# A change to a kernel

A Trainium2 kernel in raw Bass for eight cores. Each change is traced through the code before it is run; then its result is given, and at the end why.

## The inputs

From the reference program:

~~~python
D_MODEL = 1024
BATCH = 8
SEQ = 2048
DEPTH = 2
MIX_WIDTH = D_MODEL // 2
RET_HEADS = 4
RET_V_DIM = MIX_WIDTH // RET_HEADS
RET_QK_DIM = RET_V_DIM // 2
RET_CHUNK = 128
SC_WIDTH = MIX_WIDTH
SC_KERNEL = 3
CF_WIDTH = MIX_WIDTH
CF_KERNEL = 31
N_BRANCH = 3
D_FF = int(round(8 * D_MODEL / 3 / 256)) * 256
FFN_KERNEL = 3
ROPE_BASE = 10000.0
EPS = 1e-6
IN_SIZES = [RET_HEADS * RET_QK_DIM, RET_HEADS * RET_QK_DIM, MIX_WIDTH, MIX_WIDTH,
            SC_WIDTH, SC_WIDTH, SC_WIDTH, CF_WIDTH, CF_WIDTH, N_BRANCH * D_MODEL]
IN_WIDTH = sum(IN_SIZES)
def setup_inputs(seed: int = 0) -> dict:
    key = jax.random.key(seed)
    ks = jax.random.split(key, 20)
    f32 = jnp.float32
    def w(k, shape, fan_in):
        return jax.random.normal(k, shape, f32) * (fan_in ** -0.5)
    def gain(k, shape):
        return 1.0 + 0.02 * jax.random.normal(k, shape, f32)
    def small(k, shape):
        return 0.01 * jax.random.normal(k, shape, f32)
    L = DEPTH
    return {
        "x": jax.random.normal(ks[0], (BATCH, SEQ, D_MODEL), f32),
        "norm_mix_pre": gain(ks[1], (L, D_MODEL)),
        "norm_mix_post": gain(ks[2], (L, D_MODEL)),
        "norm_ffn_pre": gain(ks[3], (L, D_MODEL)),
        "norm_ffn_post": gain(ks[4], (L, D_MODEL)),
        "w_in": w(ks[5], (L, D_MODEL, IN_WIDTH), D_MODEL),
        "w_ret_out": w(ks[6], (L, MIX_WIDTH, D_MODEL), MIX_WIDTH),
        "sc_conv_w": w(ks[7], (L, SC_KERNEL, SC_WIDTH), SC_KERNEL),
        "w_sc_out": w(ks[8], (L, SC_WIDTH, D_MODEL), SC_WIDTH),
        "cf_conv_w": w(ks[9], (L, CF_KERNEL, CF_WIDTH), CF_KERNEL),
        "cf_conv_b": small(ks[10], (L, CF_WIDTH)),
        "cf_ln_g": gain(ks[11], (L, CF_WIDTH)),
        "cf_ln_b": small(ks[12], (L, CF_WIDTH)),
        "w_cf_out": w(ks[13], (L, CF_WIDTH, D_MODEL), CF_WIDTH),
        "w_o": w(ks[14], (L, D_MODEL, D_MODEL), D_MODEL),
        "w_up": w(ks[15], (L, D_MODEL, 2 * D_FF), D_MODEL),
        "ffn_conv_w": w(ks[16], (L, FFN_KERNEL, 2 * D_FF), FFN_KERNEL),
        "w_down": w(ks[17], (L, D_FF, D_MODEL), D_FF),
    }
~~~

## The kernel

This version passes the check below. Parts that the changes do not touch are left out, as marked.

~~~python
import numpy as np
import concourse.bass as bass
import concourse.mybir as mybir
from concourse.bass_utils import run_bass_kernel_spmd
F32 = mybir.dt.float32
BF16 = mybir.dt.bfloat16
AF = mybir.ActivationFunctionType
ALU = mybir.AluOpType
D = 1024
SEQ = 2048
NL = 2
NFF = 22
# ... lines 13 to 18 left out
C_ID, C_DM, C_XI, C_ZS, C_GC, C_DL = 0, 128, 640, 896, 1152, 1154
NCST = 1186
# ... lines 21 to 37 left out
def prep_layer_stream(inp, l):
# ... lines 39 to 44 left out
    for j in range(4):
        s = slice(j * 128, (j + 1) * 128)
# ... lines 47 to 51 left out
    for f in range(8):
        s = slice(f * 128, (f + 1) * 128)
# ... lines 54 to 60 left out
    for j in range(NFF):
        s = slice(j * 128, (j + 1) * 128)
# ... lines 63 to 90 left out
def make_consts():
    cst = np.zeros((128, NCST), np.float64)
    cst[:, C_ID:C_ID + 128] = np.eye(128)
    cst[:, C_DL:C_DL + 32] = np.tile(0.5 * np.eye(32), (4, 1))
# ... lines 95 to 97 left out
    for h in range(4):
        dm = np.where(c >= m, gam[h] ** np.maximum(c - m, 0), 0.0) * 0.125
        sl_ = [0, 2, 1, 3][h]
        cst[:, C_DM + sl_ * 128:C_DM + (sl_ + 1) * 128] = dm
        cst[:, C_ZS + h * 64:C_ZS + (h + 1) * 64] = (0.125 * gam[h] ** (127 - np.arange(128)))[:, None]
    p = np.arange(128)
    for ch in range(2):
        hh = ch * 2 + p // 64
        xi = gam[hh][:, None] ** (np.arange(128)[None, :] + 1.0)
        cst[:, C_XI + ch * 128:C_XI + (ch + 1) * 128] = xi
        cst[:, C_GC + ch] = gam[hh] ** 128
# ... lines 109 to 113 left out
    return cst.astype(np.float32), rope.astype(np.float32)
class Sem:
    def __init__(self, nc, name):
        self.name = name
        self.h = nc.alloc_semaphore(name=name)
        self.n = 0
        self.at = {}
    def inc(self, key, by=1):
        self.n += by
        self.at[key] = self.n
        return by
    def note(self, key):
        self.at[key] = self.n
    def count(self, key):
        return self.at.get(key, 0)
class Sketch:
    def wait_ge(self, *a):
        return self
    def then_inc(self, *a):
        return self
# ... lines 134 to 141 left out
    def wait_ge(self, sem, key):
        v = sem.count(key)
        if self.past.get(sem.name, 0) < v:
            self.past[sem.name] = v
            self.e.wait_ge(sem.h, v)
# ... lines 147 to 155 left out
    def take(self, key, sem, freed_key, n=1, at=None):
# ... lines 157 to 165 left out
def build():
# ... lines 167 to 172 left out
    cst_d = nc.dram_tensor("cst", [128, NCST], F32, kind="ExternalInput").ap()
# ... lines 174 to 178 left out
    CST = nc.alloc_sbuf_tensor("CST", [128, NCST], F32)
# ... lines 180 to 208 left out
    QT, KT, QXT = place(24, [2, 1024], BF16), place(28, [2, 1024], BF16), place(32, [2, 1024], BF16)
    ROPE = [place(66, [2, 512], F32), place(36, [2, 512], F32)]
    PR, PX = [place(40 + 4 * i, [2, 512], F32) for i in range(2)], [place(8 + 4 * i, [2, 512], F32) for i in range(2)]
# ... lines 212 to 237 left out
    top = 0
    for i, (s, name) in enumerate(stream):
        size = 2 * offs[name][1] * offs[name][2]
        if top + size > RING_B:
            top = 0
        lies.append((top, top + size))
        over.append(max([j for j in range(i) if lies[j][0] < top + size and lies[j][1] > top], default=-1))
        top += size
    def ring(s, name):
        lo, hi = lies[block_no[(s, name)]]
        return RING[:, lo // 2:hi // 2].rearrange("p (k n) -> p k n", n=offs[name][2])
    def before(s, i):
        return (s, i - 1) if i > 0 else (s - 2, 7)
    with nc.cleanup_on_exit():
        id_in, cst_in, pv_in, wd_in = Sem(nc, "id_in"), Sem(nc, "cst_in"), Sem(nc, "pv_in"), Sem(nc, "wd_in")
        gpost_in, gpre_in = Sem(nc, "gpost_in"), Sem(nc, "gpre_in")
        x_in = [Sem(nc, "x_in%d" % i) for i in range(8)]
        rope_in = [Sem(nc, "rope_in%d" % i) for i in range(2)]
        ring_in = [Sem(nc, "ring_in%d" % i) for i in range(8)]
        out_sent = [Sem(nc, "out_sent%d" % i) for i in range(8)]
        sh_in = [Sem(nc, "sh_in%d" % i) for i in range(4)]
        px_in = [Sem(nc, "px_in%d" % i) for i in range(2)]
        pre_mm, qk_mm, ret_mm, sc_mm = Sem(nc, "pre_mm"), Sem(nc, "qk_mm"), Sem(nc, "ret_mm"), Sem(nc, "sc_mm")
        cf_mm, ln_mm, mrg_mm, y_mm, up_mm = Sem(nc, "cf_mm"), Sem(nc, "ln_mm"), Sem(nc, "mrg_mm"), Sem(nc, "y_mm"), Sem(nc, "up_mm")
        pre_act, qk_act, ret_act, sc_act, cf_act = Sem(nc, "pre_act"), Sem(nc, "qk_act"), Sem(nc, "ret_act"), Sem(nc, "sc_act"), Sem(nc, "cf_act")
        ln_pool, ln_act, mrg_act, post_act, up_act = Sem(nc, "ln_pool"), Sem(nc, "ln_act"), Sem(nc, "mrg_act"), Sem(nc, "post_act"), Sem(nc, "up_act")
        cst_dve = Sem(nc, "cst_dve")
# ... lines 265 to 276 stand in the diff
        def pair(key):
            b = banks.at[key]
            return PS[:, b:b + 2, :].rearrange("p a b -> p (a b)")
        def bank_b(key):
            return PS[:, banks.at[key], :].bitcast(BF16)[:, 0:512]
        def bank_w(key):
            return PS[:, banks.at[key], :].bitcast(BF16)
        HS = [0, 2, 1, 3]
        def tensor_prog(pe):
            def block_ready(s, name):
                i = block_no[(s, name)]
                pe.wait_ge(ring_in[i % 8], i)
            def ht_ready(s, sub, t):
                pe.wait_ge(pre_act, (s, sub, t, "ht"))
            def transposes(s, sub, t, spare=None):
                k = (s, sub, t)
                if spare is None:
                    b, free = banks.take(("tr",) + k, pre_act, k + ("ht",))
                    pe.wait_ge(*free)
                else:
                    banks.at[("tr",) + k] = spare
                pe.wait_ge(pre_dve, k + ("hn",))
                for kc in range(8):
                    tr = pe.e.transpose(out=bank_w(("tr",) + k)[:, kc * 128:(kc + 1) * 128], in_=HN[sub][t % 2][:, kc * 128:(kc + 1) * 128],
                                        identity=IDB[:])
                tr.then_inc(pre_mm.h, pre_mm.inc(k))
            def qk(s, which, pt):
                W = ring(s, which)
                block_ready(s, which)
                ht_ready(s, "m", pt * 4 + 3)
                key = (s, which, pt)
# ... lines 308 to 315 left out
                if pt == 1:
                    qk_mm.note(("block", block_no[(s, which)]))
            def ret_vg(s, i):
                tok = slice(i * 128, (i + 1) * 128)
# ... lines 320 to 334 left out
            def ret_scores(s, i):
                tok = slice(i * 128, (i + 1) * 128)
# ... lines 337 to 340 left out
                for c in range(2):
                    t = pe.e.transpose(out=bank_b(("kt",) + k)[:, c * 128:(c + 1) * 128], in_=KT[:, c, tok], identity=IDB[:])
# ... lines 343 to 347 left out
                for h in range(4):
                    o = HS[h]
                    rows = slice((h % 2) * 64, (h % 2) * 64 + 64)
                    t = pe.e.matmul(bank(("s%d" % (o // 2),) + k)[:, (o % 2) * 128:(o % 2) * 128 + 128],
                                    lhsT=KT[rows, h // 2, tok], rhs=QT[rows, h // 2, tok], start=True, stop=True)
                t.then_inc(ret_mm.h, ret_mm.inc(k + ("s",)))
            def ret_out(s, i):
                l, hf = s % 2, s // 2
                n = hf * 8 + i
                tok = slice(i * 128, (i + 1) * 128)
# ... lines 358 to 365 left out
                for p in range(2):
# ... lines 367 to 369 left out
                    for h in (2 * p, 2 * p + 1):
                        cols = slice((h % 2) * 128, (h % 2) * 128 + 128)
                        t = pe.e.matmul(out[:, cols], lhsT=SMK[i % 2][:, HS[h] * 128:(HS[h] + 1) * 128],
# ... lines 373 to 384 left out
                b, free = banks.take(("at",) + k, ret_act, k + ("art",))
                pe.wait_ge(*free)
                pe.wait_ge(ret_dve, k + ("aa",))
                for k4 in range(4):
                    t = pe.e.transpose(out=bank_b(("at",) + k)[:, k4 * 128:(k4 + 1) * 128],
                                       in_=AA[i % 2][:, k4 * 128:(k4 + 1) * 128], identity=IDB[:])
                t.then_inc(ret_mm.h, ret_mm.inc(k + ("at",)))
            def ret(s):
                banks.size = 6
                for i in range(8):
                    ret_vg(s, i)
                    if i == 0:
                        cf_front(s, 0, 1)
                        cf_front(s, 1, 0)
                    ret_scores(s, i)
                    if i == 0:
                        qk(s, "k", 1)
                    elif i == 1:
                        qk(s, "q", 1)
                    if 1 <= i <= 5:
                        cf_front(s, (i + 2) // 2, i % 2)
                    elif i >= 6:
                        cf_conv(s, i - 6)
                    ret_out(s, i)
                    if i >= 1:
                        ret_tail(s, i - 1)
# ... lines 411 to 418 stand in the diff
                block_ready(s, "sc%d" % j)
                for pt in range(2):
                    for c in range(3):
                        key = (s, j, pt, c)
                        b, free = banks.take(("sc",) + key, sc_dve if c == 2 else sc_act, key)
                        pe.wait_ge(*free)
                        for kc in range(8):
                            t = pe.e.matmul(PS[:, b, :], lhsT=W[:, kc, c * 128:(c + 1) * 128],
                                            rhs=HT[:, kc, pt * 512:(pt + 1) * 512], start=kc == 0, stop=kc == 7)
                        t.then_inc(sc_mm.h, sc_mm.inc(key))
                sc_mm.note(("block", block_no[(s, "sc%d" % j)]))
            def sc_tail(s, j):
                for pt in range(2):
                    key = (s, j, pt, "u")
                    b, free = banks.take(("sc",) + key, sc_dve, key)
                    pe.wait_ge(*free)
                    pe.wait_ge(sc_dve, (s, j, 1, 2))
                    for t3 in range(3):
                        t = pe.e.matmul(PS[:, b, :], lhsT=DGS[j % 2][:, t3, :], rhs=PJ[j % 2][:, pt * 512 + t3:pt * 512 + t3 + 512],
                                        start=t3 == 0, stop=t3 == 2)
                    t.then_inc(sc_mm.h, sc_mm.inc(key))
            def sc(s):
                sc_front(s, 0)
                for j in range(4):
                    if j < 3:
                        sc_front(s, j + 1)
# ... lines 445 to 462 left out
            def cf_conv(s, j):
                for pt in range(2):
                    key = (s, j, pt, "u")
                    b, free = banks.take(("cf",) + key, cf_act, (s, j, pt, "csq"))
                    pe.wait_ge(*free)
                    pe.wait_ge(sh_in[j], s)
                    pe.wait_ge(cf_dve, (s, "wt", j))
                    for p in range(8):
                        for c in range(4):
                            t = pe.e.matmul(PS[c * 32:(c + 1) * 32, b, :], lhsT=WT[:, j, c * 8 + p, :],
                                            rhs=SH[j][:, c, pt * 512 + 4 * p:pt * 512 + 4 * p + 512], start=p == 0, stop=p == 7)
                    t.then_inc(cf_mm.h, cf_mm.inc(key))
# ... lines 475 to 485 left out
            def merge(s):
                AB = [ART, AST, ACFT]
                for f in range(8):
# ... lines 489 to 492 left out
                    for pt in range(2):
                        sl = slice(pt * 512, (pt + 1) * 512)
                        for br in range(3):
# ... lines 496 to 506 left out
                            elif br == 1:
# ... lines 508 to 576 left out
            def down(s):
                for t in range(8):
# ... lines 579 to 587 left out
                    for h, kc in order:
                        pe.wait_ge(up_pool, (s, max(kc, NFF - 2)))
# ... lines 590 to 614 left out
        def scalar_prog(act):
# ... lines 616 to 650 left out
            def qk(s, which, pt):
                key = (s, which, pt)
                b = banks.at[("qk",) + key]
                act.wait_ge(qk_mm, key)
                if pt == 1:
                    act.wait_ge(qk_dve, (s, "rope", which, 0))
                act.e.activation(out=PR[0 if which == "k" else 1], in_=PS[:, b:b + 2, :], func=AF.Copy).then_inc(qk_act.h, qk_act.inc(key))
# ... lines 658 to 695 left out
            def cf_conv(s, j):
                l = s % 2
                bias = PV[:, l, PV_CFB + j:PV_CFB + j + 1]
                act.wait_ge(pv_in, "pv")
                for pt in range(2):
                    key = (s, j, pt)
                    sl = slice(pt * 512, (pt + 1) * 512)
                    act.wait_ge(cf_mm, key + ("u",))
                    act.e.activation(out=CB[j][:, sl], in_=bank(("cf",) + key + ("u",)), func=AF.Identity, bias=bias
                                     ).then_inc(cf_act.h, cf_act.inc(key + ("cb",)))
                    act.e.activation(out=CSQ[j][:, sl], in_=bank(("cf",) + key + ("u",)), func=AF.Square, bias=bias
                                     ).then_inc(cf_act.h, cf_act.inc(key + ("csq",)))
# ... lines 708 to 716 left out
            def ln_silu(s, j):
                l = s % 2
                act.wait_ge(ln_pool, (s, j))
# ... lines 720 to 729 left out
            def up(s):
                l, hf = s % 2, s // 2
                for j in range(NFF):
                    for gv, col in ((0, PV_FGW), (1, PV_FVW)):
                        key = (s, j, gv)
                        act.wait_ge(up_mm, key)
                        act.wait_ge(up_pool, (s, j - 2))
# ... lines 737 to 744 left out
                square_x((0, "m", t))
                if 1 <= t <= 4:
                    evict((0, "m", t - 1))
            for s in range(NS):
                qk(s, "k", 0)
                if s == 0:
                    evict((s, "m", 4))
                qk(s, "q", 0)
                evict((s, "m", 6 if s > 0 else 5))
                cf_front(s, 0, 0)
                for t in range(7 if s > 0 else 6, 8):
                    evict((s, "m", t))
                for i in range(8):
                    ret_front(s, i)
                    if i == 0:
                        cf_front(s, 0, 1)
                        cf_front(s, 1, 0)
                        qk(s, "k", 1)
                    else:
                        ret_norm(s, i - 1)
                    if i == 1:
                        qk(s, "q", 1)
                    if 1 <= i <= 5:
                        cf_front(s, (i + 2) // 2, i % 2)
                    elif i >= 6:
                        cf_conv(s, i - 6)
                    if i >= 1:
# ... lines 772 to 779 stand in the diff
                for j in range(4):
                    if j < 3:
                        sc_front(s, j + 1)
                    ln_silu(s, j)
                merge(s)
                boundary(s, "f", LAG["m"])
                up(s)
                boundary(s + 1, "m", LAG["f"])
        def vector_prog(dve):
            def post_gain(k):
                s, sub, t = k
                dve.wait_ge(gpost_in, (s, sub))
                dve.wait_ge(y_mm, k)
                dve.wait_ge(post_act, k)
                dve.e.tensor_tensor(out=PN[sub][t % 2], in0=pair(("y",) + k), in1=GPOST[:], op=ALU.mult
                                    ).then_inc(post_dve.h, post_dve.inc(k + ("t",)))
            def post_add(k):
                s, sub, t = k
                dve.wait_ge(post_pool, k)
                dve.wait_ge(post_dve, k + ("t",))
                dve.e.scalar_tensor_tensor(out=X[:, t, :], in0=PN[sub][t % 2], scalar=NRM[:, 1, t:t + 1], in1=X[:, t, :],
                                           op0=ALU.mult, op1=ALU.add).then_inc(post_dve.h, post_dve.inc(k + ("x",)))
            def pre(k):
                s, sub, t = k
                dve.wait_ge(pre_pool, k)
                dve.wait_ge(gpre_in, (s, sub))
                dve.wait_ge(pre_mm, (s, sub, t - 2))
                dve.e.scalar_tensor_tensor(out=HN[sub][t % 2], in0=X[:, t, :], scalar=NRM[:, 3, t:t + 1], in1=GPRE[:],
                                           op0=ALU.mult, op1=ALU.mult).then_inc(pre_dve.h, pre_dve.inc(k + ("hn",)))
            def boundary(s, sub):
                for t in range(8):
                    post_gain((s, sub, t))
                    post_add((s, sub, t))
                    if s < NS and t >= 1:
                        pre((s, sub, t - 1))
                if s < NS:
                    pre((s, sub, 7))
            def cosine(s, which, pt):
                key = (s, which, pt)
                w = 0 if which == "k" else 1
                dve.wait_ge(rope_in[pt], s)
                dve.wait_ge(px_in[w], (s, pt))
                dve.e.tensor_tensor(out=PR[w], in0=PR[w], in1=ROPE[pt][:, 0, :].unsqueeze(1).to_broadcast([128, 2, 512]), op=ALU.mult
# ... lines 823 to 842 stand in the diff
                                    in0=QT[:, :, cols].rearrange("p c (r n) -> p c r n", n=128),
                                    in1=xi.unsqueeze(2).to_broadcast([128, 2, 4, 128]), op=ALU.mult
                                    ).then_inc(qk_dve.h, qk_dve.inc((s, "qx", pt)))
            def ret_front(s, i):
# ... lines 847 to 852 stand in the diff
                                    ).then_inc(ret_dve.h, ret_dve.inc(k + ("kz",)))
                dve.wait_ge(ret_mm, k + ("s",))
                dve.wait_ge(ret_mm, (s, i - 2, "o"))
                for ab in range(2):
                    dve.e.tensor_tensor(out=SMK[i % 2][:, ab * 256:(ab + 1) * 256], in0=bank(("s%d" % ab,) + k)[:, 0:256],
                                        in1=dmask[:, ab * 256:(ab + 1) * 256], op=ALU.mult
                                        ).then_inc(ret_dve.h, ret_dve.inc(k + ("sm%d" % ab,)))
            def ret_stats(s, i):
                k = (s, i)
                dve.wait_ge(ret_mm, k + ("o",))
                dve.wait_ge(ret_act, (s, i - 1, "on"))
                for h in range(4):
                    t = dve.e.bn_stats(out=SM[:, 40 + h * 6:46 + h * 6], in_=bank(("o",) + k)[:, h * 128:(h + 1) * 128])
                t.then_inc(ret_dve.h, ret_dve.inc(k + ("bst",)))
                dve.wait_ge(ret_dve, k + ("bst",))
                for h in range(4):
                    t = dve.e.bn_aggr(out=SM[:, 20 + h * 2:22 + h * 2], in_=SM[:, 40 + h * 6:46 + h * 6])
                t.then_inc(ret_dve.h, ret_dve.inc(k + ("mv",)))
            def ret_state(s, i):
                l, hf = s % 2, s // 2
                n = hf * 8 + i
                k = (s, i)
                if n < 15:
                    dve.wait_ge(ret_mm, k + ("kv",))
                    if i == 0:
                        dve.wait_ge(ret_dve, ("state", s))
                    else:
                        dve.wait_ge(ret_dve, (s, i - 1, "rb"))
                    for p in range(2):
                        for jj in range(2):
                            rows = slice(jj * 64, (jj + 1) * 64)
                            t = dve.e.scalar_tensor_tensor(
                                out=RS[rows, l, p, :], in0=RS[rows, l, p, :], scalar=CST[rows, C_GC + p:C_GC + p + 1],
                                in1=bank(("kv",) + k)[rows, p * 256 + jj * 128:p * 256 + (jj + 1) * 128], op0=ALU.mult, op1=ALU.add)
# ... lines 887 to 889 left out
                    for jj in range(2):
                        rows = slice(jj * 64, (jj + 1) * 64)
                        t = dve.e.tensor_copy(out=RB[rows, l, :, jj * 128:(jj + 1) * 128], in_=RS[rows, l])
                    t.then_inc(ret_dve.h, ret_dve.inc(k + ("rb",)))
            def ret_shift(s, i):
# ... lines 895 to 897 left out
                dve.wait_ge(ret_pool, k + ("rstd",))
                dve.e.scalar_tensor_tensor(out=SM[:, 12:16], in0=mv3[:, :, 0], scalar=-1.0, in1=SM[:, 4:8], op0=ALU.mult, op1=ALU.mult
                                           ).then_inc(ret_dve.h, ret_dve.inc(k + ("nmr",)))
            def ret_gate(s, i):
# ... lines 902 to 905 left out
                dve.e.tensor_tensor(out=AA[i % 2], in0=ON[i % 2], in1=SG[i % 2], op=ALU.mult).then_inc(ret_dve.h, ret_dve.inc(k + ("aa",)))
            def sc_front(s, j):
# ... lines 908 to 915 left out
                for t3 in range(3):
                    c = PV_SCW + j * 3 + t3
                    dve.e.tensor_scalar(out=DGS[j % 2][:, t3, :], in0=ident_f, scalar1=PV[:, l, c:c + 1], scalar2=None, op0=ALU.mult)
                for pt in range(2):
# ... lines 920 to 922 left out
                    dve.e.tensor_tensor(out=P[:, 2 + pt * 512:2 + (pt + 1) * 512], in0=bank(("sc",) + key + (2,)), in1=CX[pt], op=ALU.mult
# ... lines 924 to 926 left out
            def sc_tail(s, j):
                for pt in range(2):
# ... lines 929 to 931 left out
                    dve.e.tensor_tensor(out=AST[:, j, pt * 512:(pt + 1) * 512], in0=bank(("sc",) + key + ("u",)),
                                        in1=BJ[j % 2][:, pt * 512:(pt + 1) * 512], op=ALU.mult
                                        ).then_inc(sc_dve.h, sc_dve.inc(key + ("u",)))
            def cf_taps(s, first, last):
# ... lines 936 to 939 left out
                for j in range(first, last + 1):
                    w = PV[:, l, PV_CFW + j * 32:PV_CFW + (j + 1) * 32]
                    t = dve.e.tensor_tensor(out=WT[:, j], in0=CST[:, C_DL:C_DL + 32].unsqueeze(1).to_broadcast([128, 32, 32]),
                                            in1=w.unsqueeze(2).to_broadcast([128, 32, 32]), op=ALU.mult)
                t.then_inc(cf_dve.h, cf_dve.inc((s, "wt", last)))
            def cf_front(s, j, pt):
# ... lines 946 to 955 left out
                dve.e.scalar_tensor_tensor(out=G[:, j, 30 + pt * 512:30 + (pt + 1) * 512], in0=SB[pt], scalar=1.0, in1=bank(("cf",) + key + (0,)),
                                           op0=ALU.add, op1=ALU.mult).then_inc(cf_dve.h, cf_dve.inc(key))
# ... lines 958 to 970 left out
            def merge(s):
                for f in range(8):
                    for pt in range(2):
                        m = MM_[pt]
                        for br in range(3):
# ... lines 976 to 979 left out
                            dve.e.scalar_tensor_tensor(out=out, in0=SGM[br], scalar=1.0, in1=bank(("my",) + key), op0=ALU.add, op1=ALU.mult
# ... lines 981 to 984 left out
                            elif br == 2:
# ... lines 986 to 988 left out
            def halos(s):
# ... lines 990 to 994 left out
                dve.e.tensor_tensor(out=HC[:, :, :, 1], in0=h[:, :, :, 1], in1=w[:, :, :, 0], op=ALU.mult)
                dve.e.tensor_tensor(out=HC[:, :, :, 0], in0=h[:, :, :, 1], in1=w[:, :, :, 1], op=ALU.mult)
                dve.e.tensor_tensor(out=HCT[:], in0=h[:, :, :, 0], in1=w[:, :, :, 0], op=ALU.mult
# ... lines 998 to 1001 left out
            def up(s):
# ... lines 1003 to 1006 left out
                for j in range(NFF):
                    for gv, col in ((0, PV_FGW), (1, PV_FVW)):
                        key = (s, j, gv)
                        u, acc = pair(("up",) + key), ACC[j % 2][gv]
                        c = col + j * 3
                        dve.wait_ge(up_act, key)
                        dve.e.scalar_tensor_tensor(out=acc[:, 1:1024], in0=u[:, 0:1023], scalar=PV[:, l, c + 1:c + 2], in1=acc[:, 1:1024],
                                                   op0=ALU.mult, op1=ALU.add).then_inc(up_dve.h, up_dve.inc(key + (1,)))
                        dve.wait_ge(up_dve, key + (1,))
                        v = dve.e.scalar_tensor_tensor(out=acc[:, 2:1024], in0=u[:, 0:1022], scalar=PV[:, l, c:c + 1], in1=acc[:, 2:1024],
                                                       op0=ALU.mult, op1=ALU.add)
                        if hf == 1:
                            v.then_inc(up_dve.h, up_dve.inc(key + (0,)))
                            dve.wait_ge(up_dve, key + (0,))
                            v = dve.e.tensor_tensor(out=acc[:, 0:2], in0=acc[:, 0:2], in1=HC[:, gv, j, :], op=ALU.add)
                        v.then_inc(up_dve.h, up_dve.inc(key))
                up_dve.note(("halos", s))
            dve.e.memset(RS[:], 0.0)
            dve.e.memset(RB[:], 0.0).then_inc(ret_dve.h, ret_dve.inc(("state", 0)))
            ret_dve.note(("state", 1))
            dve.wait_ge(id_in, "id")
            dve.e.tensor_copy(out=IDB[:], in_=ident_f)
            dve.e.memset(ONEC[:], 1.0 / 512.0).then_inc(cst_dve.h, cst_dve.inc("idb"))
            for t in range(8):
                pre((0, "m", t))
            for s in range(NS):
                if s >= 2:
                    ret_dve.at[("state", s)] = ret_dve.count((s - 2, 7, "rb"))
                if s == 0:
# ... lines 1036 to 1051 stand in the diff
                        cf_front(s, (i + 2) // 2, i % 2)
                    ret_stats(s, i)
# ... lines 1054 to 1069 stand in the diff
                sc_front(s, 0)
                for j in range(4):
                    if j < 3:
                        sc_front(s, j + 1)
                    ln_center(s, j)
                    sc_tail(s, j)
                merge(s)
                boundary(s, "f")
                up(s)
                boundary(s + 1, "m")
        def pool_prog(pool):
            loaded = [0]
            def used(i):
                name = stream[i][1]
                if name in ("q", "k"):
                    return qk_mm, ("block", i)
                if name in ("v", "g"):
                    return ret_mm, ("block", i)
                if name.startswith("sc"):
                    return sc_mm, ("block", i)
                if name.startswith("cf"):
                    return cf_mm, ("block", i)
                if name.startswith("gb"):
                    return mrg_mm, ("block", i)
                if name.startswith("wo"):
                    return y_mm, ("block", i)
                return up_mm, ("block", i)
# ... lines 1097 to 1102 left out
                if i >= 8:
                    pool.wait_ge(*used(i - 8))
                pool.e.dma_start(out=RING[:, lo // 2:hi // 2].rearrange("p (a b) -> p a b", b=512),
                                 in_=wst_d[s % 2, :, o:o + kc * n].rearrange("p (a b) -> p a b", b=512)
                                 ).then_inc(ring_in[i % 8].h, ring_in[i % 8].inc(i, 16))
            def load_after(done, most=99):
                while most > 0 and loaded[0] < len(stream) and max(over[loaded[0]], loaded[0] - 8) <= done:
                    load(loaded[0])
                    loaded[0] += 1
                    most -= 1
            def root(dst, src, n, sem, key, eps=EPS):
                pool.e.tensor_scalar(out=dst, in0=src, scalar1=eps, scalar2=None, op0=ALU.add).then_inc(sem.h, sem.inc(key + ("eps",)))
                pool.wait_ge(sem, key + ("eps",))
                pool.e.tensor_tensor(out=dst, in0=dst, in1=HALF[:, 0:n], op=ALU.pow).then_inc(sem.h, sem.inc(key))
            def root_y(k):
                t = k[2]
                pool.wait_ge(post_act, k)
                root(NRM[:, 1, t:t + 1], NRM[:, 0, t:t + 1], 1, post_pool, k, 4 * EPS if k[1] == "f" else EPS)
            def root_x(k):
                t = k[2]
                pool.wait_ge(pre_act, k + ("ss",))
                root(NRM[:, 3, t:t + 1], NRM[:, 2, t:t + 1], 1, pre_pool, k)
            def boundary(s, sub):
                for t in range(8):
                    root_y((s, sub, t))
                    if s < NS and t >= 1:
# ... lines 1129 to 1155 stand in the diff
                    load_after(b)
                for j in range(4):
                    load_after(block_no[(s, "sc%d" % j)])
                    pool.wait_ge(ln_dve, (s, "d", j))
                    pool.wait_ge(ln_act, (s, "rstd"))
                    pool.e.tensor_tensor(out=LNT[j % 2], in0=LNT[j % 2], in1=RSTD, op=ALU.mult).then_inc(ln_pool.h, ln_pool.inc((s, j)))
                for f in range(8):
                    load_after(block_no[(s, "gb%d" % f)])
                boundary(s, "f")
                load_after(block_no[(s, "wo1")])
                for j in range(NFF):
                    if j > 0:
                        load_after(block_no[(s, "up%d" % (j - 1))])
                    if j in WD_AT:
                        c = WD_AT.index(j)
                        o = offs["wd%d" % c][0]
                        pool.wait_ge(y_mm, ("block", block_no[(s, "wo1")]))
                        pool.e.dma_start(out=WD[:, 2 * c:2 * c + 2, :].rearrange("p k (a b) -> p (k a) b", b=512),
                                         in_=wst_d[s % 2, :, o:o + 2048].rearrange("p (a b) -> p a b", b=512)
                                         ).then_inc(wd_in.h, wd_in.inc((s, c), 16))
                    pool.wait_ge(up_act, (s, j, "s"))
                    pool.wait_ge(up_dve, (s, j, 1))
                    pool.e.tensor_tensor(out=ACTT[:, j, :], in0=ACC[j % 2][1], in1=ACC[j % 2][0], op=ALU.mult
                                         ).then_inc(up_pool.h, up_pool.inc((s, j)))
                load_after(block_no[(s, "up%d" % (NFF - 1))])
                boundary(s + 1, "m")
        def sync_prog(sp):
# ... lines 1183 to 1191 left out
                    sp.e.dma_start(out=GPOST[:], in_=gbc_d[(s - 1) % 2, 3]).then_inc(gpost_in.h, gpost_in.inc((s, sub), 16))
                if s < NS:
                    sp.e.dma_start(out=GPRE[:], in_=gbc_d[s % 2, 0]).then_inc(gpre_in.h, gpre_in.inc((s, sub), 16))
            def rope(s, pt):
                c = s // 2 * 1024 + pt * 512
                sp.e.dma_start(out=ROPE[pt], in_=rope_d[:, :, c:c + 512].rearrange("t p n -> p t n")
                               ).then_inc(rope_in[pt].h, rope_in[pt].inc(s, 16))
            x_load(0, 0)
            gains(0, "m")
            sp.e.dma_start(out=ident_f, in_=cst_d[:, C_ID:C_ID + 128]).then_inc(id_in.h, id_in.inc("id", 16))
            for t in range(1, 4):
                x_load(0, t)
            rope(0, 0)
            for t in range(4, 8):
                x_load(0, t)
            def exchange(s, which, pt):
                w = 0 if which == "k" else 1
                sp.wait_ge(qk_act, (s, which, pt))
                for r in range(4):
                    sp.e.dma_start(out=PX[w][(r ^ 1) * 32:(r ^ 1) * 32 + 32], in_=PR[w][r * 32:(r + 1) * 32]
                                   ).then_inc(px_in[w].h, px_in[w].inc((s, pt), 16))
            for s in range(NS):
                exchange(s, "k", 0)
                exchange(s, "q", 0)
                if s == 0:
                    sp.e.dma_start(out=CST[:, C_DM:], in_=cst_d[:, C_DM:]).then_inc(cst_in.h, cst_in.inc("cst", 16))
# ... lines 1218 to 1226 stand in the diff
                    sp.wait_ge(cf_dve, (s, j, "gh"))
                    for d in range(4):
                        for c in range(4):
                            sp.e.dma_start(out=SH[j][d * 32:(d + 1) * 32, c, :], in_=G[c * 32:(c + 1) * 32, j, d:d + 1052]
                                           ).then_inc(sh_in[j].h, sh_in[j].inc(s, 16))
                sp.wait_ge(pre_dve, (s, "f", 7, "hn"))
                gains(s + 1, "m")
                if s % 2 == 1:
                    for t in range(8):
                        n = s // 2 * 8 + t
                        sp.wait_ge(post_dve, (s + 1, "m", t, "x"))
                        sp.e.dma_start(out=out_d[n * 128:(n + 1) * 128, :], in_=X[:, t, :]).then_inc(out_sent[t].h, out_sent[t].inc(s, 16))
                        if s + 1 < NS:
                            sp.wait_ge(out_sent[t], s)
                            x_load(s + 1, t)
                if s + 1 < NS:
                    sp.wait_ge(y_mm, ("down", s))
                    rope(s + 1, 0)
                    rope(s + 1, 1)
            for t in range(8):
                sp.wait_ge(out_sent[t], NS - 1)
        for prog in (tensor_prog, scalar_prog, vector_prog, pool_prog, sync_prog):
            prog(Eng(Sketch()))
        for s in sems:
            s.n = 0
            nc.gpsimd.sem_clear(s.h)
# ... lines 1253 to 1271 left out
def kernel(**inputs):
# ... lines 1273 to 1280 left out
    cst, rope = make_consts()
    nc = build()
    in_maps = [{"x": np.ascontiguousarray(x[b]), "wst": wst, "pv": pv, "gbc": gbc, "cst": cst, "rope": rope} for b in range(B)]
    res = run_bass_kernel_spmd(nc, in_maps, core_ids=list(range(B)))
    return np.stack([np.asarray(r["out"], np.float32) for r in res.results], axis=0)
~~~

## The check

Each version is built for the chip and then run in the instruction-level simulator with its race detector on. The run must end, and the outputs must be finite and agree with the reference within bounds. A version can fail by a data race, a semaphore race, a deadlock, NaN or inf, wrong values, a read of memory that it has not written, or a refusal by the build. The simulator fills memory that was never written with NaN and refuses most reads of bytes that still belong to an earlier tile.

## Change 1, to the kernel above

~~~diff
--- before.py
+++ after.py
@@ -265,12 +265,12 @@
         pre_dve, qk_dve, ret_dve, sc_dve = Sem(nc, "pre_dve"), Sem(nc, "qk_dve"), Sem(nc, "ret_dve"), Sem(nc, "sc_dve")
         cf_dve, ln_dve, mrg_dve, post_dve = Sem(nc, "cf_dve"), Sem(nc, "ln_dve"), Sem(nc, "mrg_dve"), Sem(nc, "post_dve")
         up_dve = Sem(nc, "up_dve")
-        qk_pool, pre_pool, post_pool, ret_pool, up_pool = Sem(nc, "qk_pool"), Sem(nc, "pre_pool"), Sem(nc, "post_pool"), Sem(nc, "ret_pool"), Sem(nc, "up_pool")
+        pre_pool, post_pool, ret_pool, up_pool = Sem(nc, "pre_pool"), Sem(nc, "post_pool"), Sem(nc, "ret_pool"), Sem(nc, "up_pool")
         sems = [id_in, cst_in, pv_in, wd_in, gpost_in, gpre_in, *x_in, *rope_in, *ring_in, *out_sent, *sh_in, *px_in,
                 pre_mm, qk_mm, ret_mm, sc_mm, cf_mm, ln_mm, mrg_mm, y_mm, up_mm,
                 pre_act, qk_act, ret_act, sc_act, cf_act, ln_act, mrg_act, post_act, up_act,
                 cst_dve, pre_dve, qk_dve, ret_dve, sc_dve, cf_dve, ln_dve, mrg_dve, post_dve, up_dve,
-                qk_pool, pre_pool, post_pool, ret_pool, up_pool, ln_pool]
+                pre_pool, post_pool, ret_pool, up_pool, ln_pool]
         banks = Banks((cst_in, "none"))
         def bank(key):
             return PS[:, banks.at[key], :]
@@ -411,8 +411,8 @@
                 for name in ("v", "g"):
                     ret_mm.note(("block", block_no[(s, name)]))
                 cf_conv(s, 2)
+                cf_conv(s, 3)
                 ret_tail(s, 7)
-                cf_conv(s, 3)
                 banks.size = 8
             def sc_front(s, j):
                 W = ring(s, "sc%d" % j)
@@ -772,8 +772,8 @@
                         ret_tail(s, i - 1)
                 ret_norm(s, 7)
                 cf_conv(s, 2)
+                cf_conv(s, 3)
                 ret_tail(s, 7)
-                cf_conv(s, 3)
                 ln_mean(s)
                 sc_front(s, 0)
                 ln_root(s)
@@ -823,20 +823,20 @@
                                     ).then_inc(qk_dve.h, qk_dve.inc(key + (0,)))
             def sine(s, which, pt):
                 key = (s, which, pt)
-                w, dst = (0, KT) if which == "k" else (1, QT)
-                cols = slice(pt * 512, (pt + 1) * 512)
+                w = 0 if which == "k" else 1
                 dve.wait_ge(rope_in[pt], s)
                 dve.wait_ge(px_in[w], (s, pt))
                 dve.e.tensor_tensor(out=PX[w], in0=PX[w], in1=ROPE[pt][:, 1, :].unsqueeze(1).to_broadcast([128, 2, 512]), op=ALU.mult
                                     ).then_inc(qk_dve.h, qk_dve.inc(key + (1,)))
+            def rotated(s, which, pt):
+                key = (s, which, pt)
+                w, dst = (0, KT) if which == "k" else (1, QT)
+                cols = slice(pt * 512, (pt + 1) * 512)
                 dve.wait_ge(qk_dve, key + (1,))
-                if pt == 1:
-                    dve.wait_ge(qk_pool, key)
                 dve.e.tensor_tensor(out=dst[:, :, cols], in0=PR[w], in1=PX[w], op=ALU.add
                                     ).then_inc(qk_dve.h, qk_dve.inc((s, "rope", which, pt)))
             def decay(s, pt):
                 cols = slice(pt * 512, (pt + 1) * 512)
-                dve.wait_ge(cst_in, "cst")
                 dve.wait_ge(qk_dve, (s, "rope", "q", pt))
                 xi = CST[:, C_XI:C_XI + 256].rearrange("p (c n) -> p c n", n=128)
                 dve.e.tensor_tensor(out=QXT[:, :, cols].rearrange("p c (r n) -> p c r n", n=128),
@@ -847,6 +847,7 @@
                 l, hf = s % 2, s // 2
                 n = hf * 8 + i
                 k = (s, i)
+                dve.wait_ge(cst_in, "cst")
                 dve.wait_ge(ret_mm, k + ("kt",))
                 dve.wait_ge(ret_mm, (s, i - 2, "kv"))
                 dve.e.tensor_tensor(out=KZ[i % 2], in0=bank_b(("kt",) + k)[:, 0:256], in1=zsfull, op=ALU.mult
@@ -1036,16 +1037,19 @@
                     cf_front(s, 0, 0)
                 cosine(s, "k", 0)
                 sine(s, "k", 0)
+                rotated(s, "k", 0)
                 if s > 0:
                     cf_front(s, 0, 0)
                 cosine(s, "q", 0)
                 sine(s, "q", 0)
-                decay(s, 0)
+                rotated(s, "q", 0)
                 for i in range(8):
                     if i == 0:
                         cf_front(s, 0, 1)
                         cf_front(s, 1, 0)
                     ret_front(s, i)
+                    if i % 4 == 0:
+                        decay(s, i // 4)
                     if i >= 1:
                         ret_gate(s, i - 1)
                     if 1 <= i <= 5:
@@ -1054,16 +1058,20 @@
                     ret_state(s, i)
                     ret_shift(s, i)
                     if i == 1:
+                        cosine(s, "k", 1)
                         sine(s, "k", 1)
                     elif i == 2:
+                        rotated(s, "k", 1)
+                        cosine(s, "q", 1)
+                    elif i == 3:
                         sine(s, "q", 1)
-                    elif i == 3:
-                        decay(s, 1)
+                        rotated(s, "q", 1)
+                    elif i == 4:
                         cf_taps(s, 0, 0)
-                    elif i == 4:
+                    elif i == 5:
                         cf_taps(s, 1, 1)
                         cf_taps(s, 2, 2)
-                    elif i == 5:
+                    elif i == 6:
                         cf_taps(s, 3, 3)
                 ret_gate(s, 7)
                 ln_var(s)
@@ -1129,27 +1137,19 @@
                         root_x((s, sub, t - 1))
                 if s < NS:
                     root_x((s, sub, 7))
-            def cosine(s, which, pt):
-                w = 0 if which == "k" else 1
-                pool.wait_ge(rope_in[pt], s)
-                pool.wait_ge(px_in[w], (s, pt))
-                pool.e.tensor_tensor(out=PR[w], in0=PR[w], in1=ROPE[pt][:, 0, :].unsqueeze(1).to_broadcast([128, 2, 512]), op=ALU.mult
-                                     ).then_inc(qk_pool.h, qk_pool.inc((s, which, pt)))
             pool.e.memset(HALF[:], -0.5).then_inc(ret_pool.h, ret_pool.inc("half"))
             pool.wait_ge(ret_pool, "half")
             for t in range(8):
-                if t == 0 or t >= 2:
+                root_x((0, "m", t))
+                if t < 6:
                     load_after(-1, 1)
-                root_x((0, "m", t))
             load_after(-1)
             for s in range(NS):
                 for i in range(8):
                     if i == 1:
                         load_after(block_no[(s, "k")])
-                        cosine(s, "k", 1)
                     elif i == 2:
                         load_after(block_no[(s, "q")])
-                        cosine(s, "q", 1)
                     pool.wait_ge(ret_dve, (s, i, "mv"))
                     root(SM[:, 4:8], SM[:, 20:28].rearrange("p (h t) -> p h t", t=2)[:, :, 1], 4, ret_pool, (s, i, "rstd"))
                 for b in range(block_no[(s, "cf0")], block_no[(s, "cf3")] + 1):
@@ -1218,9 +1218,8 @@
                     rope(0, 1)
                     sp.e.dma_start(out=PV[:], in_=pv_d).then_inc(pv_in.h, pv_in.inc("pv", 16))
                 for j in range(4):
-                    if j == 1:
-                        exchange(s, "k", 1)
-                        exchange(s, "q", 1)
+                    if j < 2:
+                        exchange(s, ("k", "q")[j], 1)
                     if j == 2:
                         sp.wait_ge(pre_dve, (s, "m", 7, "hn"))
                         gains(s, "f")
~~~

### Trace

1. The diff, hunk by hunk.
 - Semaphore `qk_pool` leaves the declarations and `sems`.
 - PE and ACT: `cf_conv(s, 3)` goes ahead of `ret_tail(s, 7)`; touches PSUM banks under `banks.size = 6`, CB[3], CSQ[3].
 - DVE: `sine` is split into `sine` (PX times sine) and `rotated` (PR + PX into KT or QT); the `qk_pool` wait goes.
 - `cst_in` wait moves from `decay` to `ret_front`.
 - DVE loop: `decay(s, 0)` and `decay(s, 1)` now follow `ret_front` at i = 0 and 4; pt 1 cosine runs on DVE; pt 1 rotations end at i = 2 and 3; `cf_taps` move one trip later.
 - Pool: `cosine` goes; prologue loads come after `root_x`, six of them.
 - SP: `exchange(k, 1)` at j = 0, `exchange(q, 1)` at j = 1.

2. Removed name. Every printed use of `qk_pool` (declaration, list, the wait in `sine`, Pool's `cosine`) is in the diff. No printed line still reads it.

3. Does `rotated` read a finished PR? Its only wait is `dve.wait_ge(qk_dve, key + (1,))`. For k, pt 1, the DVE order is cosine at i = 1 (`key + (0,)`), then sine (`key + (1,)`), then rotated at i = 2. Both increments are on qk_dve, from one strictly FIFO engine. If cosine's value is n, sine's is n+1, so the wait covers both PR and PX. For q: cosine at i = 2, rotated k before it, sine and rotated at i = 3; the key again has the later count. The Trainium skill's VectorE page warns that the pipeline drain does not make a same-engine read after write safe; here an explicit semaphore wait stands between.

4. Is PR complete and free when DVE overwrites it? `cosine` waits `rope_in[pt]` at s and `px_in[w]` at (s, pt). An exchange issues four DMAs of 16, so each adds 64, and `at` keeps the last value. That full count means all four have read PR, and they started after `qk_act`. So ACT's write and the DMA reads precede cosine. `sine` writes PX under the same wait.

5. Can exchange pt 1 overwrite PX too early now that k comes at j = 0? `sp.wait_ge(qk_act, (s, which, pt))` needs ACT's pt 1 copy, which first waits `qk_dve, (s, "rope", which, 0)`. That is the increment of `rotated(s, which, 0)`, the last reader of pt 0's PR and PX. It is also later than DVE's px_in wait at pt 0, so pt 1's +64 cannot satisfy that earlier wait by accident. The next s's pt 0 copy comes after ACT's waits on later DVE work of stage s, such as the AA and LN keys.

6. Can the exchanges make a cycle? SP, j = 0: exchange k needs ACT `qk(s, "k", 1)` at i = 0, which needs PE's qk after `ret_scores(s, 0)` and rope k 0, already issued. Then SP waits `cf_dve, (s, 0, "gh")`, produced around `cf_front(s, 0, 1)` on DVE at i = 0, ahead of `ret_front`. j = 1: exchange q needs ACT at i = 1 after `ret_norm(s, 0)`; that needs DVE work of i = 0. DVE first blocks on k's px_in at the end of i = 1, and on q's at the end of i = 2. Neither producer needs anything DVE issues after those points. No cycle appears.

7. Does `decay` after `ret_front` deadlock? `ret_front(s, 0)` waits `kt` and `s` of trip 0. Printed operands of `ret_scores` are KT and QT, not QXT; they need rope k 0 and q 0, which precede the loop. Its wait lines 337 to 340 are left out; nothing printed makes scores need ("qx", 0). PE's qk k 1 then needs banks, whose trip 0 tenants are results of `cf_front`, read in `cf_front` on ACT and DVE. DVE reaches decay(0), and PE's `ret_out(s, 0)` can use QXT. At i = 4: scores use columns 512 up of KT and QT, from rotated at i = 2 and 3, before `ret_front(s, 4)`; decay(1) follows and precedes ret_out(4). Trips 0 to 3 use columns 0 to 511, so decay(1) does not touch their QXT. The wait of `ret_out` lies in omitted lines 358 to 365; its key name is unchanged by `decay`.

8. Constants. `ret_front` reads `zsfull` and `dmask` from CST and is now first to do so on DVE, before decay(0). It has `dve.wait_ge(cst_in, "cst")` as its first wait. SP issues CST after `exchange(s, "q", 0)` at s = 0, which needs only ACT's q 0 copy. `decay`, `ret_state` and `cf_taps` come later on the same queue and are covered.

9. Do later taps reach `cf_conv` in time? PE's `cf_conv(s, 0)` at i = 6 and `cf_conv(s, 1)` at i = 7 wait ("wt", 0) and ("wt", 1). DVE produces them at the ends of i = 4 and i = 5; ("wt", 2) also at i = 5, ("wt", 3) at i = 6. Each is issued before DVE needs a PE result from behind the corresponding conv: `ret_stats(s, 6)` needs PE past conv 0, and wt 0 is earlier. `ret_stats(s, 7)` needs conv 1, and wt 1 is earlier. Taps still follow decay(1) at i = 4, as they did at i = 3.

10. Bank order at the tail. PE order is conv 2 (two banks), conv 3 (two banks), then `at`(7). ACT order is `ret_norm(7)`, conv 2, conv 3, tail 7, the same. Banks of o(7) are freed at ret_norm(7) or before, those of kv(7) by DVE's `ret_state(7)`, those of conv 2 by ACT's csq. If `at`(7) reuses a conv bank, its csq precedes ACT's ret_tail. `at`(7) also needs AA from `ret_gate(s, 7)`, which waits on nothing behind conv 3. No cycle.

11. Does the earlier CB[3]/CSQ[3] write, or the later sine q 1 beside SH[2], hit shared bytes? PR is 40 to 48 KiB, PX 8 to 16, QXT 32 to 36. The addresses of CB, CSQ, SH and AA are left out. PX and PR end at DVE i = 3, and ACT's first CB write comes after wt 0 at i = 4, so those two cannot meet. The remaining pairs cannot be tested from the printed lines.

12. Pool prologue. `root_x((0, "m", t))` needs ACT's square of X only, not a ring block, so delaying the first load blocks nothing. Six single loads plus `load_after(-1)` reach the same total. Each load with `i >= 8` keeps its own `used(i - 8)` wait, and dropping the cosine removes no guard for the ring.

13. Weighing: the moved reads of PR, PX, `zsfull` and `dmask` have a printed producer and wait. The riskiest new access is `rotated` adding PR and PX at pt 1 with the pool wait gone; `dve.wait_ge(qk_dve, key + (1,))` closes it. Residual doubt is the unseen overlays and the scores' wait lines. The forecast is a pass.

Verdict before the run: it passes the check (chance of passing: 80 in 100).

### Result

The version passed the check. It also gave the right result on a Trainium2 chip.

## Why change 1 passed

A near version failed with a data race:

~~~text
RaceCondition: Single-core race (core 0)
READ(CST) without proper synchronization with prior op WRITE(CST) that updates cst_in to 16, but this READ only waited on cst_in >= 0. The prior op is SDMA packets on HWDGE queue of SP (qSPDynamicHW) engines 0,1,2,3,4,5,6,7,8,9,10,11,12,13,14,15 (#19 on engine 0).
Prior Instruction I-20594 :  SP DMACopy out=[dt.float32@CST_set+128:[[1186, 128], [1, 1058]]] in=[dt.float32@cst_set+128:[[1186, 128], [1, 1058]]] queue=qSPDynamicHW mode=Copy oob_is_err=True cce_op=AluOpType.bypass single_packet=False ant_dge_precooked=True  update:S[cst_in]+=16
[cut]
~~~

From that version to this one (the hunks that bear on the fault; 5 others are left out):

~~~diff
--- before.py
+++ after.py
@@ -824,18 +824,18 @@
             def sine(s, which, pt):
                 key = (s, which, pt)
-                w, dst = (0, KT) if which == "k" else (1, QT)
-                cols = slice(pt * 512, (pt + 1) * 512)
+                w = 0 if which == "k" else 1
                 dve.wait_ge(rope_in[pt], s)
                 dve.wait_ge(px_in[w], (s, pt))
                 dve.e.tensor_tensor(out=PX[w], in0=PX[w], in1=ROPE[pt][:, 1, :].unsqueeze(1).to_broadcast([128, 2, 512]), op=ALU.mult
                                     ).then_inc(qk_dve.h, qk_dve.inc(key + (1,)))
+            def rotated(s, which, pt):
+                key = (s, which, pt)
+                w, dst = (0, KT) if which == "k" else (1, QT)
+                cols = slice(pt * 512, (pt + 1) * 512)
                 dve.wait_ge(qk_dve, key + (1,))
-                if pt == 1:
-                    dve.wait_ge(qk_pool, key)
                 dve.e.tensor_tensor(out=dst[:, :, cols], in0=PR[w], in1=PX[w], op=ALU.add
                                     ).then_inc(qk_dve.h, qk_dve.inc((s, "rope", which, pt)))
             def decay(s, pt):
                 cols = slice(pt * 512, (pt + 1) * 512)
-                dve.wait_ge(cst_in, "cst")
                 dve.wait_ge(qk_dve, (s, "rope", "q", pt))
                 xi = CST[:, C_XI:C_XI + 256].rearrange("p (c n) -> p c n", n=128)
@@ -848,4 +848,5 @@
                 n = hf * 8 + i
                 k = (s, i)
+                dve.wait_ge(cst_in, "cst")
                 dve.wait_ge(ret_mm, k + ("kt",))
                 dve.wait_ge(ret_mm, (s, i - 2, "kv"))
@@ -1046,6 +1049,6 @@
                         cf_front(s, 1, 0)
                     ret_front(s, i)
-                    if i == 0:
-                        decay(s, 0)
+                    if i % 4 == 0:
+                        decay(s, i // 4)
                     if i >= 1:
                         ret_gate(s, i - 1)
~~~

The easiest place to break was the first read of CST beyond the identity columns. In the kernel before the change, `decay(s, 0)` stood ahead of the loop and its `dve.wait_ge(cst_in, "cst")` came before `ret_front(s, 0)` on the Vector queue. Now `ret_front(s, 0)` runs first, and the same wait opens it, ahead of the reads of `zsfull` and `dmask`. `decay`, `ret_state` and `cf_taps` follow on that queue.

The near version already had decay after `ret_front(s, i)`, but kept the wait inside `decay`. The message gives a READ(CST) that "only waited on cst_in >= 0", against the SP copy I-20594 that raises cst_in to 16. The reader is cut. In the printed Vector code, `ret_front(0, 0)` is the only place of the near version that takes these constants ahead of the wait, through `zsfull` and `dmask`, whose definitions are left out. The two versions differ in several places, but moving this wait is what orders CST.

The deciding rule comes from the message and the code: a read of DMA-written bytes must be ordered after that DMA's completion, as by a prior wait for its full count. The Trainium skill's DMA page agrees that only the full 16 means the data landed. No cycle follows: the printed waits ahead of the CST copy on the SP queue are those of the two pt 0 exchanges, and ACT's pt 0 copies need nothing from `ret_front`. The near version on a chip: not run.

The trace in hindsight. The forecast was right. Step 8 decided it: it named `ret_front` as the new first reader of the constants and quoted the wait. One clause of step 10 is too wide: it has DVE's `ret_state(7)` free the kv(7) bank, but with `hf` = 1 the trip i = 7 has n = 15, and `if n < 15:` makes `ret_state` issue nothing there. Step 13 put `rotated` first as the riskiest access, while the near run broke at CST, which step 8 had closed. Parts of steps 5, 6, 7, 10 and 11 rest on left-out lines: ACT's later waits, the "gh" increment, the scores' and ret_out waits, who frees the banks, and the overlay addresses. The simulator pass clears those for the checker, and the right result on the chip agrees; a right result does not by itself prove every order there.

To carry over. When a function that carries a one-time DMA wait is moved later on its queue, find the new first reader of the loaded buffer and check that the wait stands before it.
